# A change to a kernel

A Trainium2 kernel in raw Bass. Each change is traced through the code before it is run; then its result is given, and at the end why.

## The inputs

From the reference program:

~~~python
D_MODEL = 1024
BATCH = 1
SEQ = 256
DEPTH = 2
N_A_LAYERS = DEPTH // 2
N_B_LAYERS = DEPTH - N_A_LAYERS
PLE_DIM = 256
SSM_DIM = D_MODEL
SSM_GROUP_DIM = 16
SSM_GROUPS = SSM_DIM // SSM_GROUP_DIM
SSM_STATE = 64
SSM_CHUNK = 128
N_HEADS = 8
HEAD_DIM = 64
Q_BLOCK = 128
REL_BUCKETS = 32
REL_MAX_EXACT = REL_BUCKETS // 2
REL_MAX_DIST = 128
D_FF = 2816
CONV_WIDTH = 3
NEG_INF = -1e30
EPS = 1e-6
A_HEADS = 8
A_KV_HEADS = 2
A_WIDTH = A_HEADS * HEAD_DIM
A_KV_WIDTH = A_KV_HEADS * HEAD_DIM
IDX_HEADS = 4
IDX_DIM = 64
IDX_SCALE = (IDX_HEADS * IDX_DIM) ** -0.5
TOPK_MAX = 256
POOL_WINDOWS = (2, 4, 8, 16)
POOL_GROUP = 128
POOL_WIDTH = POOL_GROUP * len(POOL_WINDOWS)
EVEN_MIX_WIDTH = A_WIDTH + POOL_WIDTH
EVEN_IN_COLS = A_WIDTH + 2 * A_KV_WIDTH + IDX_HEADS * IDX_DIM + IDX_DIM + IDX_HEADS + POOL_WIDTH
C_HEADS = 16
C_WIDTH = C_HEADS * HEAD_DIM
D_FF_2 = -(-8 * D_MODEL // (3 * 256)) * 256
N_EVEN = (DEPTH + 1) // 2
N_ODD = DEPTH // 2
def setup_inputs(seed=0):
    out = dict(first_inputs(seed))
    for name, value in second_inputs(seed + 1).items():
        if name != "x":
            out[name + "_2"] = value
    return out
def setup_inputs(seed=0):
    import zlib
    import numpy as np
    out = dict(_drawn_inputs(seed))
    spreads = {}
    factors = {'ssm_norm': 3.835,
     'ssm_lambda_re': 8.0,
     'lambda_q1': 3.418,
     'lambda_k1': 4.62,
     'lambda_q2': 2.94,
     'lambda_k2': 4.326,
     'ple_norm': 3.691,
     'ev_q_norm_g_2': 8.0,
     'ev_k_norm_g_2': 8.0}
    for name, (base, spread) in spreads.items():
        noise = np.random.default_rng([zlib.crc32(name.encode()), seed]).standard_normal(out[name].shape)
        drawn = base * np.exp(spread * noise) if base else spread * noise
        out[name] = __import__('jax').numpy.asarray(drawn.astype(out[name].dtype))
    for name, factor in factors.items():
        out[name] = (out[name] * factor).astype(out[name].dtype)
    return out
~~~

## The kernel

This version passes the check below. Parts that the changes do not touch are left out, as marked.

~~~python
import math
from contextlib import ExitStack
import numpy as np
import concourse.bass as bass
from concourse import mybir
P = 128
D = 1024
T = 256
KT = D // P
TT = T // P
FF = 2816
STEPS = FF // (2 * P)
GROUPS, GDIM, STATE = 64, 16, 64
PAIRS = GROUPS // 2
HEADS, HD = 8, 64
# ... lines 16 to 24 left out
SPLIT = 3
# ... lines 26 to 30 left out
START, BANK, N_SLOTS, _u = {}, {}, 0, 0
for _name, _n in STAGES:
    START[_name], BANK[_name] = N_SLOTS, _u
    N_SLOTS += _n
    _u += {"ffn": 2 * STEPS, "ple": 4}.get(_name[:3], _n)
UNITS = ["s5", "ffn0", "ple0", "q", "kv", "diff", "ffn1", "ple1", "even", "mixed", "ffn2",
         "odd", "stick", "ffn3"]
UNIT = {n: i for i, n in enumerate(UNITS)}
SET = dict(s5=1, ffn0=0, ple0=0, q=1, kv=0, diff=1, ffn1=0, ple1=0, even=1, mixed=1,
           ffn2=0, odd=0, stick=1, ffn3=0)
# ... lines 41 to 49 left out
MIX = 15264
# ... lines 51 to 59 left out
def stick_pair(t):
    return STICK_AT.index(t) if t in STICK_AT else None
def heads_at(times, t):
    return [h for h, u in enumerate(times) if u == t]
def normed_at(t):
# ... lines 65 to 71 stand in the diff
            kind, g = order[i][0], int(order[i][1])
            return START[name] + (g if kind == "v" else 4 + 2 * g + (kind == "q"))
    return s
class Count:
    def __init__(self, sem):
        self.sem, self.n, self.i, self.per = sem, 0, None, 0
# ... lines 78 to 80 left out
        self.i, self.per, self.base = i, per, self.n
# ... lines 82 to 84 left out
class Counts:
# ... lines 86 to 91 left out
    def up(self, ins, name):
        c = self.of(name)
        c.n += 1
        ins.then_inc(c.sem, 1)
    def up_and_wait(self, ins, name):
        self.up(ins, name)
        self.eng.wait_ge(self.of(name).sem, self.of(name).value())
# ... lines 99 to 102 left out
    def wait(self, name, k=1):
        c = self.of(name)
        c.n += k
        self.eng.wait_ge(c.sem, c.value())
# ... lines 107 to 113 left out
def program(nc, a, out):
    f32, f32r = mybir.dt.float32, mybir.dt.float32r
    ALU, ACT, AX = mybir.AluOpType, mybir.ActivationFunctionType, mybir.AxisListType
    ctx = ExitStack()
    with ctx:
        def sb(name, shape, dt=f32):
            return ctx.enter_context(nc.sbuf_tensor(name, shape, dt))
        ring = sb("ring", [P, RING, 2048])
        with nc.sbuf_tensor("s5_work", [P, 2, SPLIT, 2048], f32) as s5_work:
            pass
        w_hi = sb("w_hi", [P, SPLIT, 2048], f32r)
        w_lo = sb("w_lo", [P, SPLIT, 2048], f32r)
# ... lines 126 to 131 left out
        with nc.sbuf_tensor("mix_r", [P, MIX], f32r) as mix_r:
            pass
        mix = sb("mix", [P, MIX])
        with nc.sbuf_tensor("s5_cm", [P, 2, 2, PAIRS, 32], f32) as s5_cm:
# ... lines 136 to 138 left out
        acc = ctx.enter_context(nc.psum_tensor("acc", [P, 4, 512], f32))
        up = [ctx.enter_context(nc.psum_tensor(f"up{i}", [P, 2, T], f32)) for i in range(2)]
        side = ctx.enter_context(nc.psum_tensor("side", [P, 2, 512], f32))
        aux = [side[:, i] for i in range(2)]
        eps, neg_lam, sub_g, lam_e = little[:, 0:1], little[:, 1:2], little[:, 2:3], little[:, 3:5]
        def pcol(name, lo=0, n=None):
            s, e = COLS[name]
            return par[:, s + lo:(s + lo + n) if n else e]
        ident, ones = pcol("ident"), pcol("ones")
# ... lines 148 to 150 left out
        def sem(name):
            if name not in sems:
                sems[name] = ctx.enter_context(nc.semaphore(name))
            return sems[name]
# ... lines 155 to 157 left out
        dma = {n: sem(f"dma_{n}") for n in DMAS}
        def carve(*sizes):
            at, views = 0, []
            for shape in sizes:
                n = int(np.prod(shape))
                v = mix[:, at:at + n]
                if len(shape) == 2:
                    v = v.rearrange("p (a b) -> p a b", a=shape[0])
                if len(shape) == 3:
                    v = v.rearrange("p (a b c) -> p a b c", a=shape[0], b=shape[1])
                views.append(v)
                at += n
            assert at <= MIX, at
            return views
# ... lines 172 to 179 left out
        def halves(v, n=32):
# ... lines 181 to 192 left out
        (f_u, f_c, f_gg, f_h, f_pe) = carve((4, 258), (4, T), (2, T), (2, T), (4, T))
        gate_ps, val_ps, h_ps = side[:, 0, 0:T], side[:, 1, 0:T], side[:, 1, T:2 * T]
        (d_k, d_q, d_v, d_bias, d_tmp, d_sq, d_l, d_a, d_at, d_st, d_half) = carve(
            (KT, T), (KT, T), (TT, D), (HEADS, T), (3, 2 * T), (2, 2 * T), (2, 2 * T), (2, T),
            (2, 2 * T), (64,), (P,))
        at = KT * T * 2 + TT * D + HEADS * T + 12 * T + 8 * T + 64 + P
# ... lines 199 to 220 stand in the diff
            return v.rearrange("p (j s) -> p s j", s=2)
        def hi(name):
            return opnd[SET[name]][:, 0]
        def lo(name):
            return opnd[SET[name]][:, 1]
        block = ctx.enter_context(nc.Block())
        @block.sync
        def _(sp):
# ... lines 229 to 239 left out
            def steady(first, turns):
                with sp.Fori(0, turns) as i:
                    for r in range(RING):
                        sp.wait_ge(sem("w_ready"), i * RING + (first - RING + r + 1))
                        load(r, bass.ds(i * RING + (first + r), 1))
            def listed(first, end):
                for s in range(first, end):
# ... lines 247 to 253 stand in the diff
                listed(first, done)
            steady(done, (N_SLOTS - done) // RING)
            listed(N_SLOTS // RING * RING, N_SLOTS)
            c = Counts(sp, sem)
# ... lines 258 to 262 left out
        def _(pool):
# ... lines 264 to 284 left out
            first = START["glu"] + 2
            c.wait("w_hi_ready", first - START["glu"])
            c.wait("w_ready", first)
# ... lines 288 to 291 left out
            def low_parts(first, end):
                cuts = [first] + [s for s in sorted(borders) if first < s < end] + [end]
                for a, b in zip(cuts, cuts[1:]):
                    if a in borders:
                        pool.wait_ge(sem("lo_ready"), KT * (UNIT[borders[a]] + 1))
                    steady(a, b)
            def steady(first, end):
# ... lines 299 to 302 left out
                turns = (end - first) // RING
                with pool.Fori(0, turns) as i:
                    c.enter(i, w_hi_ready=RING, w_ready=RING)
                    for k in range(RING):
                        low_part(first, k)
# ... lines 308 to 314 stand in the diff
                wdt = 2 ** g
                c.up_and_wait(nc.gpsimd.tensor_tensor(dst[:, g:, 16:], src[:, g:, 16:], src[:, g:, 16 - wdt:16 + T - wdt],
                                                      ALU.add), "pool_step")
                src, dst = dst, e_pa if g % 2 == 0 else e_pb
            pool.wait_ge(dma["causal"], 48)
            for g in range(4):
                c.up(nc.gpsimd.tensor_tensor(e_cnt[:, g], e_cnt[:, g], (e_pa if g % 2 else e_pb)[:, g, 16:], ALU.mult),
# ... lines 322 to 328 stand in the diff
            A = nc.scalar.activation
            ahead = [START["glu"]]
            def high_part(s, i=None):
                dyn = 0 if i is None else i
# ... lines 333 to 338 stand in the diff
            def high_parts_to(s):
                while ahead[0] <= min(s, N_SLOTS - 1):
                    high_part(ahead[0])
                    ahead[0] += 1
            def new_operand(name, squares=True):
                for m in range(KT):
                    c.up(A(hi(name)[:, m], x[:, m], ACT.Copy, scale=gain(name, m)), "hi_ready")
                    if squares:
                        c.up(A(sq[:, m], x[:, m], ACT.Square), "sq_ready")
            def from_psum(name, m, src, buf, scale=1.0):
                b = buf[:, m % 2]
                if m >= 2:
                    act.wait_ge(sem("lo_ready"), KT * UNIT[name] + m - 1)
                c.up_and_wait(A(b, src, ACT.Copy, scale=scale), "act_step")
                c.up(A(hi(name)[:, m], b, ACT.Copy), "hi_ready")
            def rms(tokens=False, folded=True):
# ... lines 355 to 359 left out
                c.up_and_wait(A(rstd[:], aux[1][:, 0:T], ACT.Ln, scale=1.0 / ((QUAD if folded else 1) * D), bias=eps),
# ... lines 361 to 384 left out
            def decay(n):
                if n:
                    c.wait("s5_scan", 2)
                src = w[:, 9, 4 * n:4 * n + 4].unsqueeze(2).broadcast_to([P, 4, P - 1])
# ... lines 389 to 459 left out
                act.wait_ge(sem("mm_done"), s + 1)
# ... lines 461 to 502 left out
            def ple(l, ends):
# ... lines 504 to 506 left out
                for g in range(4):
# ... lines 508 to 510 left out
                    high_parts_to(S + g + 4)
                    for m in (2 * g, 2 * g + 1):
                        operand_tile(ends[0], m)
                for name in ends[1:]:
                    new_operand(name, squares=False)
            def residual(name, S, lead=2):
# ... lines 517 to 538 stand in the diff
                b = n % 2
                for e in range(2):
# ... lines 541 to 554 stand in the diff
            pe_operand(0)
            ffn(0, "ple0")
            act.wait_ge(dma["bias_w"], 16)
            act.dma_start(d_bias, a["scratch_toeplitz"]).then_inc(dma["bias_r"], 16)
            ple(0, ["q", "kv"])
            S = START["kvq"]
            high_parts_to(S + 2)
            c.wait("mix_free")
            act.dma_start(d_half, a["halves"]).then_inc(dma["halves"], 16)
            rms(True)
            def diff_square(n):
                if n >= 2:
                    act.wait_ge(sem("qk_ready"), n - 1)
                c.wait("hn_raw")
                c.up(A(d_sq[:, n % 2], d_tmp[:, n % 3], ACT.Square), "hn_sq")
            def diff_root(n):
                c.wait("hn_ssq")
                b = d_sq[:, n % 2]
                c.up_and_wait(A(b, acc[:, 3], ACT.Ln, scale=1.0 / HD, bias=eps), "hn_ln")
                c.up(A(b, b, ACT.Exp, scale=-0.5), "hn_rstd")
            def diff_exps():
                for qb in range(2):
                    c.wait("diff_max")
                    nk = P * (qb + 1)
                    for e in range(2):
                        L = d_l[:, qb].rearrange("p (c k) -> p c k", c=2)[:, e, 0:nk]
                        c.up(A(L, L, ACT.Exp, bias=d_st[:, 40 + 2 * qb + e:41 + 2 * qb + e],
                               accum_out=d_st[:, 44 + 2 * qb + e:45 + 2 * qb + e]), "diff_exps")
            for t in range(2, DIFF_HALVES):
# ... lines 584 to 592 left out
                for h in heads_at(DIFF_PV, t - 2):
                    c.wait("o_ssq")
                    c.up_and_wait(A(d_q[:, h], aux[h % 2][:, T:2 * T], ACT.Ln, scale=1.0 / P, bias=eps), "o_ln")
# ... lines 596 to 604 left out
                for h in heads_at(DIFF_OUT, t):
                    act.wait_ge(sem("mm_done"), S + 1 + DIFF_ORDER.index("q3"))
# ... lines 607 to 612 left out
            ple(1, ["even"])
            S = START["evin"]
            high_parts_to(S + 2)
            c.wait("mix_free")
            act.dma_start(e_half, a["halves"]).then_inc(dma["halves"], 16)
            act.dma_start(e_causal, a["causal"]).then_inc(dma["causal"], 16)
# ... lines 619 to 649 stand in the diff
            c.wait("mix_free")
            act.dma_start(k_mask, a["stickmask"]).then_inc(dma["stickmask"], 16)
            act.dma_start(k_tri, a["tri"]).then_inc(dma["stickmask"], 16)
            rms(True)
            for t in range(STICK_HALVES):
# ... lines 655 to 663 left out
                if p is not None:
                    c.wait("z_abs")
                    b = k_t[:, p % 2]
                    c.up_and_wait(A(b, b, ACT.Exp, scale=-1.0), "act_step")
# ... lines 668 to 675 left out
        def _(dve):
            c = Counts(dve, sem)
            V = nc.vector
            def step(ins):
                c.up_and_wait(ins, "dve_step")
# ... lines 681 to 684 left out
            def low_of(name, m, buf):
                c.wait("hi_ready")
                c.up(V.tensor_tensor(lo(name)[:, m], buf[:, m % 2], hi(name)[:, m].bitcast(f32), ALU.subtract),
                     "lo_ready")
            def over_rms(dst, u):
                c.up_and_wait(V.tensor_tensor(dst, up[u][:], rstd[:].unsqueeze(1).broadcast_to([P, 2, T]), ALU.mult),
                              "up_free")
# ... lines 692 to 720 left out
                dve.wait_ge(sem("mm_done"), START["w_in"] + s + 1)
# ... lines 722 to 818 left out
                    dve.wait_ge(sem("lo_ready"), KT * UNIT["s5"] + m - 1)
# ... lines 820 to 868 left out
                    dve.wait_ge(sem("mm_done"), s + k + 1 if i is None else i * 6 + (s + k + 1))
# ... lines 870 to 920 left out
            def ple(l, ends):
                S = START[f"ple{l}"]
                u0 = BANK[f"ple{l}"]
                c.wait("rstd")
                for g in range(4):
                    b = 2 * (g % 2)
                    dve.wait_ge(sem("mm_done"), S + g + 2)
# ... lines 928 to 932 left out
                    for e in range(2):
                        m = 2 * g + e
                        c.up_and_wait(V.tensor_tensor(x[:, m], x[:, m], f_c[:, b + e], ALU.add), "x_ready")
# ... lines 936 to 941 left out
            def residual(name, S, u0, third=None):
                for g in range(4):
                    dve.wait_ge(sem("mm_done"), S + g + 1)
                    for e in range(2):
                        m = 2 * g + e
                        o = third[:, e * T:e * T + T] if third is not None and g == 2 else up[(u0 + g) % 2][:, e]
                        c.up_and_wait(V.tensor_tensor(x[:, m], x[:, m], o, ALU.add), "x_ready")
                    c.tell("up_free")
                    for e in range(2):
                        low_tile(name, 2 * g + e)
            def values(s, u, dst, n):
                dve.wait_ge(sem("mm_done"), s + 1)
                for t in range(TT):
                    step(V.tensor_scalar(dst[:, t], up[u][:, t, 0:n], tok[:, 2 + t:3 + t], None, ALU.mult))
            def head_raw(n, s, u, tmp):
# ... lines 957 to 974 stand in the diff
                L = lbuf[:, b].rearrange("p (c k) -> p c k", c=2)[:, :, 0:nk]
                c.wait("exps", 2)
                if n >= 2:
                    c.wait("at_ps")
                r = st[:, 48 + 2 * b:50 + 2 * b]
                step(V.reciprocal(r, st[:, 44 + 2 * b:46 + 2 * b]))
# ... lines 981 to 987 left out
                    c.up(V.tensor_scalar(ab[:, 1, 0:nk], L[:, 1], r[:, 1:2], None, ALU.mult), "probs")
                dve.wait_ge(sem("probs"), c.of("probs").value())
# ... lines 990 to 992 left out
            S, u0 = START["kvq"], BANK["kvq"]
# ... lines 994 to 1004 left out
            def diff_normed(n):
# ... lines 1006 to 1008 left out
                dst = (d_k if name[0] == "k" else d_q)[:, 2 * g:2 * g + 2]
# ... lines 1010 to 1013 left out
            def diff_logits(h):
                c.wait("diff_scores")
                for qb in range(2):
                    nk = P * (qb + 1)
                    L = d_l[:, qb].rearrange("p (c k) -> p c k", c=2)[:, :, 0:nk]
                    bias = d_bias[:, h, 0:T] if qb else d_bias[:, h, P:T]
# ... lines 1020 to 1023 left out
            def diff_probs(h):
                if h:
                    c.wait("diff_at_ps")
                for qb in range(2):
                    nk = P * (qb + 1)
                    L = d_l[:, qb].rearrange("p (c k) -> p c k", c=2)[:, :, 0:nk]
# ... lines 1030 to 1036 left out
            for t in range(2, DIFF_HALVES):
# ... lines 1038 to 1051 left out
                for h in heads_at(DIFF_OUT, t):
                    dve.wait_ge(sem("o_norm"), h + 1)
                    c.wait("hi_ready")
# ... lines 1055 to 1060 left out
            S, u0 = START["evin"], BANK["evin"]
            c.wait("rstd_tok")
            dve.wait_ge(sem("mm_done"), S + 1)
# ... lines 1064 to 1069 left out
            def even_normed(n):
                c.wait("hn_rstd")
                src = e_tmp[:, n % 3].rearrange("p (a t) -> p a t", a=2)
                bc = e_sq[:, n % 2].rearrange("p (a t) -> p a t", a=2)
                if n == 0:
                    c.up_and_wait(V.scalar_tensor_tensor(e_k, src[:, 0], pcol("evqk", 0, 1), bc[:, 0],
                                                         ALU.mult, ALU.mult), "qk_ready")
                else:
# ... lines 1078 to 1094 stand in the diff
                    step(V.max(e_m8, sc))
                    step(V.match_replace(sc, e_m8, sc, TAKEN))
                    if r in between:
                        between[r]()
                step(V.tensor_scalar(sc, sc, TAKEN / 2, NEG, ALU.is_gt, ALU.mult))
# ... lines 1100 to 1132 stand in the diff
            c.wait("rstd_tok")
            c.wait("rstd")
            def stick_projection(i):
                kind, g, u = STICK_ORDER[i][0], int(STICK_ORDER[i][1]), (u0 + i) % 2
# ... lines 1137 to 1139 left out
                else:
                    dve.wait_ge(sem("mm_done"), S + i + 1)
# ... lines 1142 to 1144 left out
            mask = k_mask.unsqueeze(1).broadcast_to([P, 2, 384])
# ... lines 1146 to 1175 left out
        def _(pe):
            c = Counts(pe, sem)
            MM = nc.tensor.matmul
            used = [0]
            def slot_ready(s, i=None):
                pe.wait_ge(sem("w_ready"), s + 1 if i is None else i * 6 + (s + 1))
            def bank(i=None, loop_uses=0):
                u = used[0]
                used[0] += 1
                if u >= 2:
                    pe.wait_ge(sem("up_free"), u - 1 if i is None else i * 4 + (u - 1))
                return up[u % 2]
# ... lines 1188 to 1207 left out
            def between(k, fold, tokens):
                if fold and k == 0:
                    all_sums()
                if tokens and k == 3:
                    token_rstd(tokens)
            def up_slot(name, s, i=None, fresh=False, sums=False, fold=False, tokens=0):
                slot_ready(s, i)
                o = bank(i)
                w_h, w_l = weights_hi(s), weights_lo(s)
                for k in range(KT):
                    if fresh:
                        c.wait("hi_ready")
                        c.wait("lo_ready")
                    for m in range(2):
                        w = slice((2 * k + m) * P, (2 * k + m + 1) * P)
                        ins = three(o[:, m], w_h[:, w], w_l[:, w], hi(name)[:, k], lo(name)[:, k],
                                    k == 0 and m == 0, k == KT - 1)
                    if sums and k == KT // 2 - 1:
                        square_sums(0)
                    between(k, fold, tokens)
                c.up(ins, "mm_done")
                if sums:
                    square_sums(1)
# ... lines 1231 to 1237 stand in the diff
                        c.wait("hi_ready")
                        c.wait("lo_ready")
# ... lines 1240 to 1247 stand in the diff
                o = bank()
                b = s % SPLIT
                for k in range(KT):
                    if fresh:
                        c.wait("hi_ready")
                        c.wait("lo_ready")
# ... lines 1254 to 1339 left out
            def s5_out(n):
                M, b = n // 2, n % 2
                def bank(i):
                    return side[:, M % 2, i * T:i * T + T]
# ... lines 1344 to 1349 left out
                for k, v in enumerate((s_pc[:, n % 2, 0], s_pc[:, n % 2, 1], s_ps[:, n % 2, 0], s_ps[:, n % 2, 1])):
# ... lines 1351 to 1353 left out
                    for i in range(2):
                        for odd in range(2):
                            for e in range(2):
# ... lines 1357 to 1360 left out
                                ins = MM(o, s5_cm[:, r, 1 - odd, pair], rhs, start=False, stop=(k == 3),
                                         tile_position=(0, 32 * q), skip_group_check=True)
# ... lines 1363 to 1426 left out
            def ple(l):
                S = START[f"ple{l}"]
                assert used[0] == BANK[f"ple{l}"]
                c.wait("pe_ready", 2)
                ins = down_slot(S, 6, True, True, added=8 * (1 + 3 * l))
# ... lines 1432 to 1458 stand in the diff
            assert used[0] == BANK["kvq"]
            def diff_half(i, half, o):
                b, kind = (S + i) % SPLIT, DIFF_ORDER[i][0]
                name = "q" if kind == "q" else "kv"
                if DIFF_ORDER[i] == "k0" and half == 0:
                    c.wait("hi_ready", KT)
                    c.wait("lo_ready", KT)
                for k in range(4 * half, 4 * half + 4):
                    if i == 0:
                        c.wait("hi_ready")
                        c.wait("lo_ready")
                    for m in range(2):
                        first, last = k == 0 and m == 0, k == KT - 1
# ... lines 1472 to 1492 left out
                pe.wait_ge(sem("qk_ready"), 1 + DIFF_NORMED.index(DIFF_ORDER.index(f"k{h // 2}")))
# ... lines 1494 to 1508 left out
            def diff_values(h):
# ... lines 1510 to 1515 left out
                o, v, at = aux[h % 2], d_v[:, :, h * P:(h + 1) * P], d_at[:, h % 2]
                MM(o[:, 0:T], v[:, 0], at[:, 0:T], start=True, stop=False, skip_group_check=True)
                c.up(MM(o[:, P:T], v[:, 1], at[:, T:T + P], start=False, stop=True, skip_group_check=True), "diff_pv")
            wo = START["wo"]
            fill = {24: [(0, range(4))], 25: [(1, range(4))], 26: [(0, [4]), (1, [4])],
                    27: [(0, [5]), (1, [5]), (2, range(4))], 28: [(2, [4, 5]), (0, [6]), (1, [6]), (2, [6])],
                    29: [(0, [7]), (1, [7]), (2, [7])]}
            banks = {}
# ... lines 1524 to 1549 left out
            up_slot("diff", wo + 3)
            ffn(1, "ffn1")
            ple(1)
# ... lines 1553 to 1623 stand in the diff
            def stick_half(i, half, o):
                b, token = (S + i) % SPLIT, STICK_ORDER[i][0] == "v"
                for k in range(4 * half, 4 * half + 4):
                    if i == 0:
                        c.wait("hi_ready")
                        c.wait("lo_ready")
                    for m in range(2):
                        first, last = k == 0 and m == 0, k == KT - 1
# ... lines 1632 to 1645 left out
            def stick_logits(p):
                pe.wait_ge(sem("stick_qkv"), 1 + STICK_ORDER.index(f"q{p // 2}"))
# ... lines 1648 to 1665 left out
            def stick_values(p):
# ... lines 1667 to 1669 left out
                    pe.wait_ge(sem("hi_ready"), KT * UNIT["stick"] + p - 1)
                for q in range(2):
                    for e in range(2):
                        h, r = 2 * p + e, HD * e
                        ins = MM(aux[p % 2][r:r + HD, q * P:T], k_v[:, q, h * HD:(h + 1) * HD],
                                 k_a[:, p % 2, 384 * e + q * T:384 * e + T + q * P], start=(q == 0), stop=(q == 1),
                                 tile_position=(0, r), skip_group_check=True)
                c.up(ins, "stick_pv")
            out = START["out"]
            fill = {24: [(0, range(4))], 25: [(0, range(4, 6)), (1, range(2))], 26: [(1, range(2, 6))],
                    28: [(0, [6]), (1, [6])], 29: [(0, [7]), (1, [7])]}
            banks = {}
# ... lines 1682 to 1723 left out
    glu = i["ssm_w_glu"][0]
# ... lines 1725 to 1822 left out
~~~

## The check

Each version is built for the chip and then run in the instruction-level simulator with its race detector on. The run must end, and the outputs must be finite and agree with the reference within bounds. A version can fail by a data race, a semaphore race, a deadlock, NaN or inf, wrong values, a read of memory that it has not written, or a refusal by the build. The simulator fills memory that was never written with NaN and refuses most reads of bytes that still belong to an earlier tile.

## Change 1, to the kernel above

~~~diff
--- before.py
+++ after.py
@@ -65,7 +65,13 @@
     return [n for n, i in enumerate(DIFF_NORMED) if 2 * i == t]
 def stats_at(t):
     return [n for n, i in enumerate(DIFF_NORMED) if 2 * i + (3 if n == 0 else 2) == t]
+EVEN_ORDER = [0, 1, 2, 5, 6, 3, 4]
+EVEN_STEPS = 13
+MIXED_ORDER = [4, 5, 6, 7, 0, 1, 2, 3]
 def streamed(s):
+    i = s - START["evin"]
+    if 0 <= i < len(EVEN_ORDER):
+        return START["evin"] + EVEN_ORDER[i]
     for name, order in (("kvq", DIFF_ORDER), ("qkv", STICK_ORDER)):
         i = s - START[name]
         if 0 <= i < len(order):
@@ -199,22 +205,18 @@
         d_row = d_a.rearrange("p a b -> p (a b)")[0:HEADS, 0:384]
         d_oh = d_sq.rearrange("p a b -> p (a b)")[0:33, 0:384 + HEADS]
         (e_v, e_k, e_q, e_pl, e_tmp, e_sq, e_l, e_a, e_at, e_mask, e_causal, e_w, e_rel, e_st, e_m8,
-         e_out, e_cnt, e_pw, e_half, e_u, e_pa) = carve(
+         e_cnt, e_pw, e_half, e_u, e_pa, e_pb) = carve(
             (TT, P), (T,), (4, T), (3, T), (3, 2 * T), (2, 2 * T), (2, 2 * T), (2, 2 * T), (4, 2 * T),
-            (2, T), (2, T), (TT, 4), (T,), (64,), (8,), (2, T), (4, T), (4, P), (P,),
-            (4, 16 + T), (4, 16 + T))
-        at = 256 + 256 + 4 * T + 3 * T + 5 * 2 * T
-        e_sq_r = mix_r[:, at:at + 4 * T].rearrange("p (a b) -> p a b", a=2)
-        at += 2 * 2 * T
-        e_half_r = mix_r[:, at:at + P]
-        e_pb = e_tmp.rearrange("p a b -> p (a b)")[:, 0:4 * (16 + T)].rearrange("p (a b) -> p a b", a=4)
+            (2, T), (2, T), (TT, 4), (T,), (64,), (8,), (4, T), (4, P), (P,),
+            (4, 16 + T), (4, 16 + T), (4, 16 + T))
         (k_k, k_q, k_v, k_mask, k_tri, k_z, k_t, k_b, k_a, k_out) = carve(
             (KT, T), (KT, T), (TT, D), (384,), (P,), (3, 768), (2, 768), (2, 768), (2, 768), (2, T))
-        last_hi, last_lo = mix_r[:, 0:2048], mix_r[:, 3 * 2048:4 * 2048]
+        last_hi = {START["wo"] + 3: mix_r[:, 0:2048], START["evout"] + 3: mix_r[:, 512:2560]}
+        last_lo = {START["wo"] + 3: mix_r[:, 6144:8192], START["evout"] + 3: mix_r[:, 2560:4608]}
         def weights_hi(s):
-            return last_hi if s == START["wo"] + 3 else w_hi[:, s % SPLIT]
+            return last_hi[s] if s in last_hi else w_hi[:, s % SPLIT]
         def weights_lo(s):
-            return last_lo if s == START["wo"] + 3 else w_lo[:, s % SPLIT]
+            return last_lo[s] if s in last_lo else w_lo[:, s % SPLIT]
         def heads(v):
             return v.rearrange("p (e q) -> p e q", e=2)
         def by_parity(v):
@@ -247,7 +249,7 @@
                     sp.wait_ge(sem("w_ready"), s - RING + 1)
                     load(s % RING, slice(streamed(s), streamed(s) + 1))
             done = RING
-            for name in ("kvq", "qkv"):
+            for name in ("kvq", "evin", "qkv"):
                 first = START[name] // RING * RING
                 steady(done, (first - done) // RING)
                 done = first + 3 * RING
@@ -308,7 +310,7 @@
                     c.leave(turns)
                 for s in range(first + turns * RING, end):
                     low_part(s)
-            low_parts(START["glu"] + SPLIT, START["evout"] + SPLIT)
+            low_parts(START["glu"] + SPLIT, START["evout"])
             c.wait("pool_in", 2)
             src, dst = e_u, e_pb
             for g in range(4):
@@ -322,7 +324,7 @@
                      "pool_step")
             pool.wait_ge(sem("pool_step"), c.of("pool_step").value())
             c.up(nc.gpsimd.tensor_tensor(e_cnt, e_cnt, e_u[:, :, 16:], ALU.subtract), "pooled")
-            low_parts(START["evout"] + SPLIT, N_SLOTS)
+            low_parts(START["evout"], N_SLOTS)
         @block.scalar
         def _(act):
             c = Counts(act, sem)
@@ -333,6 +335,8 @@
                 act.wait_ge(ring_full[s % RING], dyn * 16 + 16 * (s // RING + 1))
                 if s == START["wo"] + 3:
                     act.wait_ge(sem("diff_scores"), HEADS)
+                elif s == START["evout"] + 3:
+                    act.wait_ge(sem("scores"), 8)
                 elif s >= START["glu"] + SPLIT:
                     act.wait_ge(sem("mm_done"), dyn * RING + (s - SPLIT + 1))
                 c.up(A(weights_hi(s), ring[:, s % RING], ACT.Copy), "w_hi_ready")
@@ -517,22 +521,6 @@
                 for m in range(KT):
                     high_parts_to(S + m // 2 + (3 if m >= 6 else lead))
                     operand_tile(name, m)
-            def head_norms(n, count, raw, sqb, sq_r, first, banks):
-                if n < count:
-                    if n >= 2:
-                        act.wait_ge(sem("qk_ready"), first + n - 1)
-                    c.wait("hn_raw")
-                    c.up_and_wait(A(sqb[:, n % 2], raw[:, n % 3], ACT.Square), "act_step")
-                    if n:
-                        act.wait_ge(sem("hn_ssq"), first + n)
-                    c.up(A(sq_r[:, 0], sqb[:, n % 2], ACT.Copy), "hn_sq")
-                if 1 <= n <= count:
-                    b = sqb[:, (n - 1) % 2]
-                    c.wait("hn_ssq")
-                    dve_read = sem("hn_lo")
-                    act.wait_ge(dve_read, n)
-                    c.up_and_wait(A(b, banks[(n - 1) % 2], ACT.Ln, scale=1.0 / HD, bias=eps), "hn_ln")
-                    c.up(A(b, b, ACT.Exp, scale=-0.5), "hn_rstd")
             def softmax_exp(n, lbuf, st):
                 nk = P * (n % 2 + 1)
                 c.wait("neg_max")
@@ -541,14 +529,6 @@
                     L = lbuf[:, b].rearrange("p (c k) -> p c k", c=2)[:, e, 0:nk]
                     c.up(A(L, L, ACT.Exp, bias=st[:, 40 + 2 * b + e:41 + 2 * b + e],
                            accum_out=st[:, 44 + 2 * b + e:45 + 2 * b + e]), "exps")
-            def attn_copy(n, at, per):
-                nk = n % 2 + 1
-                c.wait("at_ps")
-                src = up[n % 2][:].rearrange("p a t -> p (a t)").rearrange("p (j k q) -> p j k q", j=per, k=4 // per)
-                for j in range(per):
-                    t = (n // 2) % 2
-                    dst = at[:, per * t + j].rearrange("p (k q) -> p k q", k=2)[:, 0:nk, (n % 2) * P:(n % 2) * P + P]
-                    c.up(A(dst, src[:, j, 0:nk], ACT.Copy), "at_sb")
             act.dma_start(f_pe[:, 0:2], a["p0"]).then_inc(dma["pe0"], 16)
             c.wait("bias_sb")
             act.dma_start(a["scratch"], d_row.unsqueeze(1).broadcast_to([HEADS, P, 384])).then_inc(dma["bias_w"], 16)
@@ -619,31 +599,60 @@
             act.dma_start(e_cnt, a["count"]).then_inc(dma["causal"], 16)
             act.dma_start(e_pw, a["pool_w"]).then_inc(dma["causal"], 16)
             rms(True)
-            e_relu = e_at.rearrange("p a b -> p (a b)").rearrange("p (q h k) -> p q h k", q=2, h=4)
-            for n in range(3 + 1):
-                high_parts_to(S + (3, 5, 6, 8)[n])
-                if n in (1, 2):
-                    nk = P * n
-                    c.wait("idx_ps")
-                    c.up(A(e_relu[:, n - 1, :, 0:nk], acc[:, 0:4, 0:nk], ACT.Relu), "idx_relu")
-                if n == 0:
-                    act.wait_ge(dma["halves"], 32)
-                    c.up(A(e_half_r, e_half, ACT.Copy), "half_r")
-                head_norms(n, 3, e_tmp, e_sq, e_sq_r, 8, [aux[0], aux[1]])
+            def even_square(n):
+                if n >= 2:
+                    act.wait_ge(sem("qk_ready"), 8 + n - 1)
+                c.wait("hn_raw")
+                c.up(A(e_sq[:, n % 2], e_tmp[:, n % 3], ACT.Square), "hn_sq")
+            def even_root(n):
+                c.wait("hn_ssq")
+                b = e_sq[:, n % 2]
+                c.up_and_wait(A(b, aux[n % 2], ACT.Ln, scale=1.0 / HD, bias=eps), "hn_ln")
+                c.up(A(b, b, ACT.Exp, scale=-0.5), "hn_rstd")
+            def index_relu(qb):
+                c.wait("idx_ps")
+                scores = acc[:, 0:4, 0:P * (qb + 1)]
+                c.up(A(scores, scores, ACT.Relu), "idx_relu")
+            def even_probs_copy(n):
+                h, qb = n // 2, n % 2
+                c.wait("at_ps")
+                if h >= 2:
+                    act.wait_ge(sem("pv"), h - 1)
+                for e in range(2):
+                    dst = e_at[:, 2 * (h % 2) + e].rearrange("p (k q) -> p k q", k=2)[:, 0:qb + 1, qb * P:qb * P + P]
+                    src = acc[:, 2, e * T:e * T + T].rearrange("p (k q) -> p k q", k=2)[:, 0:qb + 1]
+                    c.up(A(dst, src, ACT.Copy), "at_sb")
+            high_parts_to(S + 3)
+            even_square(0)
+            high_parts_to(S + 4)
+            even_root(0)
+            index_relu(0)
+            high_parts_to(S + 5)
+            index_relu(1)
+            high_parts_to(S + 8)
+            even_square(1)
+            even_root(1)
+            even_square(2)
             high_parts_to(S + 9)
-            for n in range(8 + 5):
-                if 3 <= n < 11:
-                    attn_copy(n - 3, e_at, 2)
+            for n in range(EVEN_STEPS):
+                if n == 3:
+                    c.wait("pool_ps", 4)
+                    for m in range(4):
+                        c.up(A(hi("mixed")[:, 4 + m], up[(BANK["evout"] + m // 2) % 2][:, m % 2], ACT.Copy,
+                               scale=pcol("pscale", m, 1)), "hi_ready")
+                if 2 <= n < 10:
+                    even_probs_copy(n - 2)
                 if n < 8:
                     softmax_exp(n, e_l, e_st)
-                if n >= 6 and n % 2 == 0:
+                if n == 1:
+                    even_root(2)
+                if n >= 5 and n % 2:
+                    h = (n - 5) // 2
                     c.wait("pv")
-                    h = n // 2 - 3
-                    from_psum("mixed", h, aux[h % 2][:, 0:T], e_out)
-            for m in range(4):
-                c.wait("pool_ps")
-                from_psum("mixed", 4 + m, acc[:, m, 0:T], e_out, pcol("pscale", m, 1))
-            residual("ffn2", START["evout"])
+                    c.up(A(hi("mixed")[:, h], aux[h % 2][:, 0:T], ACT.Copy), "hi_ready")
+                if n == 9:
+                    high_parts_to(S + 10)
+            residual("ffn2", START["evout"], lead=3)
             ffn(2, "odd")
             S = START["qkv"]
             high_parts_to(S + 2)
@@ -957,18 +966,6 @@
                 dve.wait_ge(sem("mm_done"), s + 1)
                 over_rms(tmp[:, n % 3].rearrange("p (a t) -> p a t", a=2), u)
                 c.tell("hn_raw")
-            def head_low(n, sqb, sq_r):
-                dve.wait_ge(sem("hn_sq"), 8 + n + 1)
-                c.up(V.tensor_tensor(sq_r[:, 1], sqb[:, n % 2], sq_r[:, 0].bitcast(f32), ALU.subtract), "hn_lo")
-            def softmax_head(n, lbuf, st, bias):
-                nk = P * (n % 2 + 1)
-                b = n % 2
-                L = lbuf[:, b].rearrange("p (c k) -> p c k", c=2)[:, :, 0:nk]
-                c.wait("scores")
-                S2 = acc[:, 2 * b:2 * b + 2, 0:nk]
-                c.up_and_wait(V.scalar_tensor_tensor(L, S2, HD ** -0.5, bias.unsqueeze(1).broadcast_to([P, 2, nk]),
-                                                     ALU.mult, ALU.add), "scores_read")
-                c.up(V.tensor_reduce(st[:, 40 + 2 * b:42 + 2 * b], L, AX.X, ALU.max, negate=True), "neg_max")
             def softmax_tail(n, lbuf, abuf, st, diff):
                 nk = P * (n % 2 + 1)
                 b = n % 2
@@ -1078,17 +1075,20 @@
                     c.up_and_wait(V.scalar_tensor_tensor(e_q[:, 2 * n - 2:2 * n], src, pcol("evqk", 1, 1), bc,
                                                          ALU.mult, ALU.mult), "qk_ready")
             def pooled_slot(g):
-                dve.wait_ge(sem("mm_done"), S + 6 + g)
-                over_rms(e_u[:, 2 * g:2 * g + 2, 16:], (u0 + 5 + g) % 2)
+                dve.wait_ge(sem("mm_done"), S + 4 + g)
+                over_rms(e_u[:, 2 * g:2 * g + 2, 16:], (u0 + 3 + g) % 2)
                 c.tell("pool_in")
-            e_relu = e_at.rearrange("p a b -> p (a b)").rearrange("p (q h k) -> p q h k", q=2, h=4)
             def index(qb, between):
                 nk = P * (qb + 1)
                 sc = e_mask[:, qb, 0:nk]
                 c.wait("idx_relu")
                 for h in range(4):
-                    step(V.scalar_tensor_tensor(sc, e_relu[:, qb, h, 0:nk], e_w[:, qb, h:h + 1],
-                                                sc if h else e_causal[:, qb, 0:nk], ALU.mult, ALU.add))
+                    ins = V.scalar_tensor_tensor(sc, acc[:, h, 0:nk], e_w[:, qb, h:h + 1],
+                                                 sc if h else e_causal[:, qb, 0:nk], ALU.mult, ALU.add)
+                    if h < 3:
+                        step(ins)
+                    else:
+                        c.up_and_wait(ins, "idx_read")
                 if -1 in between:
                     between[-1]()
                 for r in range(SEL // 8):
@@ -1100,33 +1100,46 @@
                 step(V.tensor_tensor(sc, sc, e_causal[:, qb, 0:nk], ALU.add))
             def raw(n, s):
                 head_raw(n, S + s, (u0 + s) % 2, e_tmp)
-            def low(n):
-                head_low(n, e_sq, e_sq_r)
+            def even_logits(n):
+                nk, b = P * (n % 2 + 1), n % 2
+                L = e_l[:, b].rearrange("p (c k) -> p c k", c=2)[:, :, 0:nk]
+                mask = e_mask[:, b, 0:nk]
+                c.wait("scores")
+                c.up_and_wait(V.scalar_tensor_tensor(L, acc[:, 0:2, 0:nk], HD ** -0.5,
+                                                     mask.unsqueeze(1).broadcast_to([P, 2, nk]), ALU.mult, ALU.add),
+                              "scores_read")
+                c.up(V.tensor_reduce(e_st[:, 40 + 2 * b:42 + 2 * b], L, AX.X, ALU.max, negate=True), "neg_max")
             raw(0, 1)
             step(V.tensor_copy(e_pl[:, 0], e_tmp[:, 0, T:2 * T]))
-            low(0)
-            for b in (e_u, e_pa):
+            for b in (e_u, e_pa, e_pb):
                 step(V.memset(b[:, :, 0:16], 0.0))
             dve.wait_ge(sem("mm_done"), S + 3)
             over_rms(e_pl[:, 1:3], (u0 + 2) % 2)
             c.tell("idx_ready")
             dve.wait_ge(dma["causal"], 48)
-            index(0, {4: lambda: raw(1, 3), 7: lambda: low(1)})
-            even_normed(0)
-            index(1, {-1: lambda: raw(2, 4), 1: lambda: low(2), 3: lambda: even_normed(1), 5: lambda: pooled_slot(0)})
-            even_normed(2)
-            step(V.memset(e_pb[:, :, 0:16], 0.0))
-            pooled_slot(1)
-            for n in range(8 + 4):
+            index(0, {-1: lambda: even_normed(0), 2: lambda: pooled_slot(0)})
+            index(1, {0: lambda: pooled_slot(1), 4: lambda: raw(1, 5)})
+            even_normed(1)
+            raw(2, 6)
+            for n in range(EVEN_STEPS):
                 if n < 8:
-                    softmax_head(n, e_l, e_st, e_mask[:, n % 2, 0:P * (n % 2 + 1)])
+                    even_logits(n)
                 if 1 <= n <= 8:
                     softmax_tail(n - 1, e_l, e_a, e_st, False)
-                if n >= 7 and n % 2:
-                    low_of("mixed", (n - 7) // 2, e_out)
-            for m in range(3, KT):
-                low_of("mixed", m, e_out)
-            residual("ffn2", START["evout"], BANK["evout"])
+                if n == 2:
+                    even_normed(2)
+                if n in (3, 4):
+                    c.wait("hi_ready", 2)
+                    for m in (2 * n - 6, 2 * n - 5):
+                        c.up(V.scalar_tensor_tensor(lo("mixed")[:, 4 + m], up[(BANK["evout"] + m // 2) % 2][:, m % 2],
+                                                    pcol("pscale", m, 1), hi("mixed")[:, 4 + m].bitcast(f32),
+                                                    ALU.mult, ALU.subtract), "lo_ready")
+                if n >= 6 and n % 2 == 0:
+                    h = (n - 6) // 2
+                    c.wait("hi_ready")
+                    c.up(V.tensor_tensor(lo("mixed")[:, h], aux[h % 2][:, 0:T], hi("mixed")[:, h].bitcast(f32),
+                                         ALU.subtract), "lo_ready")
+            residual("ffn2", START["evout"], BANK["evout"], acc[:, 3])
             ffn(2, "odd")
             c.tell("mix_free")
             S, u0 = START["qkv"], BANK["qkv"]
@@ -1231,7 +1244,7 @@
             def begin_slot(s):
                 slot_ready(s)
                 return bank()
-            def slot_part(name, s, o, ks, fresh=True):
+            def slot_part(name, s, o, ks, fresh=True, order=range(KT)):
                 b = s % SPLIT
                 for k in ks:
                     if fresh:
@@ -1240,8 +1253,8 @@
                     for m in range(2):
                         w = slice((2 * k + m) * P, (2 * k + m + 1) * P)
                         ins = three(o[:, m], w_hi[:, b, w], w_lo[:, b, w], hi(name)[:, k], lo(name)[:, k],
-                                    k == 0 and m == 0, k == KT - 1)
-                if ks[-1] == KT - 1:
+                                    k == order[0] and m == 0, k == order[-1])
+                if ks[-1] == order[-1]:
                     c.up(ins, "mm_done")
             def token_slot(name, s, fresh=False, fold=False, tokens=0):
                 slot_ready(s)
@@ -1432,27 +1445,6 @@
                 c.up(ins, "mm_done")
                 for g in range(4):
                     up_slot(f"ple{l}", S + g + 1, fresh=(g == 0), sums=(g == 0), fold=(g == 1))
-            def head_stats(n, sq_r, half_r, banks):
-                c.wait("hn_sq")
-                c.wait("hn_lo")
-                if n >= 2:
-                    c.wait("hn_ln")
-                MM(banks[n % 2], half_r, sq_r[:, 0], start=True, stop=False, skip_group_check=True)
-                c.up(MM(banks[n % 2], half_r, sq_r[:, 1], start=False, stop=True, skip_group_check=True), "hn_ssq")
-            def transposes(n, abuf, per):
-                nk = n % 2 + 1
-                c.wait("probs")
-                if n >= 2:
-                    c.wait("at_sb", per)
-                for j in range(per):
-                    for k in range(nk):
-                        o = 4 // per * j + k
-                        ins = nc.tensor.transpose(up[n % 2][:, o // 2, (o % 2) * P:(o % 2 + 1) * P],
-                                                  abuf[:, n % 2, j * T + k * P:j * T + (k + 1) * P], ident)
-                c.up(ins, "at_ps")
-            def head_values(h, o, v, at, rows):
-                MM(o[:, 0:T], v[:, 0], at[:, 0:T], start=True, stop=False, skip_group_check=True)
-                return MM(o[:, P:T], v[:, 1], at[:, T + P:2 * T], start=False, stop=True, skip_group_check=True)
             ffn(0, "ffn0")
             ple(0)
             S = START["kvq"]
@@ -1553,71 +1545,95 @@
             S = START["evin"]
             assert used[0] == BANK["evin"]
             token_slot("even", S, fresh=True)
-            banks = [aux[0], aux[1]]
             up_slot("even", S + 1, fold=True, tokens=3)
-            up_slot("even", S + 2)
-            c.wait("half_r")
-            head_stats(0, e_sq_r, e_half_r, banks)
+            def even_stats(n):
+                c.wait("hn_sq")
+                if n == 0:
+                    pe.wait_ge(dma["halves"], 32)
+                if n == 2:
+                    c.wait("hn_ln")
+                c.up(MM(aux[n % 2], e_half, e_sq[:, n % 2], start=True, stop=True, skip_group_check=True), "hn_ssq")
             def index_scores(qb):
-                c.wait("idx_relu" if qb else "idx_ready")
+                c.wait("idx_read" if qb else "idx_ready")
                 for h in range(4):
                     r = slice(HD * (h % 2), HD * (h % 2) + HD)
                     ins = MM(acc[:, h, 0:P * (qb + 1)],
                              e_pl[r, 1 + h // 2, qb * P:(qb + 1) * P], e_pl[r, 0, 0:P * (qb + 1)],
                              start=True, stop=True)
                 c.up(ins, "idx_ps")
-            index_scores(0)
-            up_slot("even", S + 3)
-            index_scores(1)
-            up_slot("even", S + 4)
-            head_stats(1, e_sq_r, e_half_r, banks)
+            def even_slot(i, cut, between):
+                o = begin_slot(S + i)
+                slot_part("even", S + i, o, range(cut), fresh=False)
+                between()
+                slot_part("even", S + i, o, range(cut, KT), fresh=False)
+            even_slot(2, 4, lambda: even_stats(0))
+            even_slot(3, 2, lambda: index_scores(0))
+            even_slot(4, 2, lambda: index_scores(1))
             up_slot("even", S + 5)
-            up_slot("even", S + 6)
-            head_stats(2, e_sq_r, e_half_r, banks)
-            c.wait("hn_ln", 2)
-            c.wait("idx_relu")
-            c.wait("qk_ready", 3)
-            pe.wait_ge(sem("up_free"), BANK["evout"])
+            even_slot(6, 4, lambda: even_stats(1))
             def even_scores(n):
                 h, qb = n // 2, n % 2
-                if n >= 2:
-                    c.wait("scores_read")
+                if n in (0, 4):
+                    pe.wait_ge(sem("qk_ready"), 8 + 2 + n // 4)
+                c.wait("scores_read" if n else "idx_read")
                 for e in range(2):
                     r = slice(HD * e, HD * e + HD)
-                    ins = MM(acc[:, 2 * (n % 2) + e, 0:P * (qb + 1)], e_q[r, h, qb * P:(qb + 1) * P],
+                    ins = MM(acc[:, e, 0:P * (qb + 1)], e_q[r, h, qb * P:(qb + 1) * P],
                              e_k[r, 0:P * (qb + 1)], start=True, stop=True)
                 c.up(ins, "scores")
-            for n in range(8 + 4):
+            def even_transposes(n):
+                c.wait("probs")
+                if n:
+                    c.wait("at_sb", 2)
+                for e in range(2):
+                    for k in range(n % 2 + 1):
+                        ins = nc.tensor.transpose(acc[:, 2, e * T + k * P:e * T + k * P + P],
+                                                  e_a[:, n % 2, e * T + k * P:e * T + (k + 1) * P], ident)
+                c.up(ins, "at_ps")
+            def even_values(h):
+                pe.wait_ge(sem("at_sb"), 4 * (h + 1))
+                if h == 0:
+                    c.wait("hn_ln", 2)
+                if h >= 2:
+                    pe.wait_ge(sem("hi_ready"), KT * UNIT["mixed"] + 4 + h - 1)
+                    pe.wait_ge(sem("lo_ready"), KT * UNIT["mixed"] + 4 + h - 1)
+                for e in range(2):
+                    v = aux[h % 2][HD * e:HD * e + HD]
+                    at = e_at[:, 2 * (h % 2) + e]
+                    MM(v[:, 0:T], e_v[:, 0, HD * e:HD * e + HD], at[:, 0:T], start=True, stop=False,
+                       tile_position=(0, HD * e), skip_group_check=True)
+                    ins = MM(v[:, P:T], e_v[:, 1, HD * e:HD * e + HD], at[:, T + P:2 * T], start=False, stop=True,
+                             tile_position=(0, HD * e), skip_group_check=True)
+                c.up(ins, "pv")
+            out = START["evout"]
+            fill = {4: [(0, [4, 5])], 5: [(0, [6, 7])], 6: [(1, [4, 5])], 7: [(1, [6, 7])], 8: [(0, [0]), (1, [0])],
+                    9: [(2, [4, 5, 6, 7])], 10: [(0, [1]), (1, [1]), (2, [0, 1])], 11: [(0, [2]), (1, [2]), (2, [2])],
+                    12: [(0, [3]), (1, [3]), (2, [3])]}
+            for n in range(EVEN_STEPS):
                 if n < 8:
                     even_scores(n)
-                if 3 <= n < 11:
-                    transposes(n - 3, e_a, 2)
-                if n == 11:
-                    c.wait("at_sb", 4)
-                    o = begin_slot(START["evout"])
-                    slot_part("mixed", START["evout"], o, range(2))
-                if n >= 5 and n % 2:
-                    h = (n - 5) // 2
-                    pe.wait_ge(sem("at_sb"), 4 * (h + 1))
-                    if h >= 2:
-                        pe.wait_ge(sem("hi_ready"), KT * UNIT["mixed"] + h - 1)
-                    for e in range(2):
-                        v = aux[h % 2][HD * e:HD * e + HD]
-                        at = e_at[:, 2 * (h % 2) + e]
-                        MM(v[:, 0:T], e_v[:, 0, HD * e:HD * e + HD], at[:, 0:T], start=True, stop=False,
-                           tile_position=(0, HD * e), skip_group_check=True)
-                        ins = MM(v[:, P:T], e_v[:, 1, HD * e:HD * e + HD], at[:, T + P:2 * T], start=False, stop=True,
-                                 tile_position=(0, HD * e), skip_group_check=True)
-                    c.up(ins, "pv")
-                if n == 9:
-                    c.wait("scores_read", 2)
+                for g, ks in fill.get(n, []):
+                    if ks[0] == 4:
+                        slot_ready(out + g)
+                        if g < 2:
+                            pe.wait_ge(sem("lo_ready"), KT * UNIT["mixed"] + 2 * g + 2)
+                        if g == 2:
+                            used[0] += 1
+                            banks.append(acc[:, 3].rearrange("p (a t) -> p a t", a=2))
+                    slot_part("mixed", out + g, banks[g], ks, fresh=(g == 0), order=MIXED_ORDER)
+                if n == 0:
+                    even_stats(2)
+                if 2 <= n < 10:
+                    even_transposes(n - 2)
+                if 4 <= n <= 10 and n % 2 == 0:
+                    even_values((n - 4) // 2)
+                if n == 2:
+                    banks = [bank(), bank()]
                     c.wait("pooled")
                     for m in range(4):
-                        c.up(MM(acc[:, m, 0:T], e_pw[:, m], e_cnt[:, m], start=True, stop=True), "pool_ps")
-            S = START["evout"]
-            slot_part("mixed", S, o, range(2, KT))
-            for g in range(1, 4):
-                up_slot("mixed", S + g)
+                        c.up(MM(banks[m // 2][:, m % 2], e_pw[:, m], e_cnt[:, m], start=True, stop=True,
+                                skip_group_check=True), "pool_ps")
+            up_slot("mixed", out + 3)
             ffn(2, "ffn2")
             S = START["qkv"]
             assert used[0] == BANK["qkv"]
~~~

### Trace

1. Hunks in order.
 - `EVEN_ORDER`, `EVEN_STEPS`, `MIXED_ORDER` are added, and `streamed` permutes the evin slots.
 - The `mix` carve drops `e_out`, makes `e_pb` its own buffer and drops the f32r views. `last_hi`/`last_lo` become dicts with an entry for evout+3.
 - The SP listed ranges gain "evin".
 - Pool breaks its `low_parts` at evout instead of evout+3.
 - ACT waits `scores` >= 8 for evout+3. `head_norms` and `attn_copy` give way to `even_square`, `even_root`, `index_relu` (in place in `acc`) and `even_probs_copy`.
 - DVE gets `even_logits`, new `idx_read`, moved pooled slots, direct lo of "mixed", and `acc[:, 3]` as third residual bank.
 - PE gets `order`, `even_slot`, single-bank transposes in `acc[:, 2]` and a `fill` table.

2. Space in `mix`, in fp32 elements: 256, 512, 1536 (`e_q`), 2304 (`e_pl`), 3840 (`e_tmp`), 4864 (`e_sq`), 5888, 6912, 8960 (`e_at`), 9472, 9984, 9992, 10248, 10312, 10320, 11344 (`e_cnt`), 11856, 11984, 13072, 14160, 15248. That is below `MIX` = 15264, so the assert holds.

3. Weight order. Slots S+3, S+4 now stream columns 5, 6 (pool), and S+5, S+6 stream 3, 4 (q). DVE uses `S + 4 + g` with bank `u0 + 3 + g`, and `raw(1, 5)`, `raw(2, 6)`. Up banks are freed in the order 0, 1, 2, 3, 4, 5, 6, matching PE's `up_free` >= u-1. SP: `done = first + 3 * RING` covers kvq's 12 slots, so RING is at least 5 or 6; 7 evin slots fit. evin to qkv is 7+4+33 = 44 slots, so the ranges do not overlap.

4. Does evout+3 overwrite live data? `last_hi` is 512:2560 (`e_q`, `e_pl`, start of `e_tmp`), and `last_lo` is 2560:4608 (rest of `e_tmp`, part of `e_sq`). ACT waits `scores` >= 8, so every read of `e_q` is done. The fifth score waited `qk_ready` >= 11, so `even_normed(2)` has read `e_tmp` and `e_sq`. Pool follows through `w_hi_ready`. `e_k` at 256:512 is outside. In ffn2, `f_u` and its neighbours alias this range, but the DVE residual waits `mm_done` for evout+3 first.

5. Pool's low parts. If evout+3 fell inside a `Fori` body, `weights_lo` would be `last_lo` on every turn. The borders and the head of `steady` are left out (288 to 291, 299 to 302), so this is not settled here. A border at ffn2 would leave four slots, fewer than one turn.

6. Projections, checked for a deadlock.
 - ACT's S+3 needs `mm_done` S+1, and `even_square(0)` needs raw(0,1).
 - PE slot 2 stops at k=4 for stats 0. Slot 3 runs two k, then `idx_ready`, which needs only slot 2.
 - ACT's S+4 needs slot 1. `even_root(0)` precedes `index_relu(0)`, and DVE's `even_normed(0)` comes after `idx_read`.
 - PE slot 4 then waits `idx_read` 1, available. ACT's S+8 needs `mm_done` S+6; slot 5 needs bank u0+3, freed by `pooled_slot(0)`.
 - Slot 6 needs bank u0+4, freed at r=0 of index(1). Stats 1 needs raw(1,5) at r=4, which needs slot 5 only. raw(2,6) needs slot 6, finished after stats 1.
 No cycle.

7. In-place ReLU in `acc`: PE's second index scores wait `idx_read`, incremented by DVE's fourth read. `even_scores(0)` takes `idx_read` 2. PSUM access by ACT and DVE is fp32, and each DVE instruction has one PSUM tensor, so the operands are legal.

8. Stats banks. The old PE waits on `hn_lo` go; is `aux[0]` safe? `hn_sq` 3 is incremented after `even_root(1)`, so both Lns are past. The PE count of `hn_ln` inherited from the hidden diff part might be low. Even so, `even_values(0)` waits `at_sb` >= 4, whose copies come at ACT n=2, 3, after `even_root(2)` at n=1. That closes both banks. `e_half` is guarded by `dma["halves"]` >= 32.

9. Attention, first trips.
 - PE n=0 needs `qk_ready` 10; n=1 to 7 need `scores_read` n.
 - DVE n=1 does tail 0; PE n=2 transposes 0 into `acc[:, 2]`, ACT n=2 copies.
 - PE n=3 waits `at_sb` 2. PE n=4 needs `qk_ready` 11, from DVE n=2, after ACT's n=1 root.
 - `even_logits(2)` overwrites `e_l[0]` only after tail 0 on DVE, ended by the `probs` wait. `e_a` is protected by `c.wait("at_ps")`, with transposes n-2 issued at PE step n.
 - `e_at` reuse: `pv` >= h-1.

10. Pool matmuls use `up[(u0+7)%2]` and the next, after `bank()` waits up to u0+7 (raw 2). The Trainium skill's PSUM page says that `first_mm` clears bits, not data, over the bank. The second T columns therefore keep the first result. evout slot 0 at n=4 would overwrite them, but `lo_ready` base+2 is awaited, and slot 1 at n=6 awaits base+4. DVE's `lo` waits `hi_ready` first, so ACT has finished reading too and no two engines meet in one bank.

11. Operand set: "even" and "mixed" share `opnd[1]`. ACT's first "mixed" write at n=3 follows its `mm_done` >= S+7 wait for S+9. DVE passed the same value in raw(2,6). Both are after slot 6.

12. Order of tiles. ACT makes 4 to 7, then 0 to 3, DVE the same (n=3: 0,1; n=4: 2,3), and PE consumes 4,5,6,7,0,1,2,3. Each of the slots 0 to 2 gets all eight k in `fill`. `start` is at k=4, m=0, and the m=1 half finds cleared bits and overwrites. `mm_done` fires at k=3, all in n=12, in slot order.

13. Late trips. PE n=8 needs lo base+5: `pv` 1 at PE n=4, ACT n=5, DVE n=6. `even_values(2)` needs the same. n=10 needs base+6 from DVE n=8, n=11 base+7 from DVE n=10. At n=12 PE needs base+8: `pv` 4 from PE n=10, ACT n=11, DVE n=12. All are produced without PE's later steps. ACT's S+10 at n=9 needs eight scores, given at PE n=7.

14. Residual. evout+3 is use u0+10 and waits `up_free` u0+9, told by g=0 and g=1. Before g=1's tell, DVE's `low_tile` for m=0, 1 needs only `lead=3`, already satisfied at evout+3. For m=2, ACT's evout+4 needs `mm_done` evout+2, done at n=12. g=2 reads `acc[:, 3]` and still tells, so ffn2's counts stay right. `acc[:, 3]` was last read by the index pass, already awaited through `idx_read`.

15. Pool's `e_pb` pad is zeroed by DVE with `e_u` and `e_pa` before `pool_in`. Pool reaches that work after the low part of S+6, whose high part ACT makes before the loop, and evout's low parts follow `pooled`. PE waits `pooled` at n=2 and `slot_ready(out)` only at n=4, so this agrees.

16. Weighing: no printed line gives a race, a cycle, a wrong tile or an unwritten read. The riskiest new access is the evout+3 weights over `e_q`, `e_tmp` and `e_sq`, closed by `act.wait_ge(sem("scores"), 8)`. The remaining doubt is Pool's hidden loop split around evout+3. The forecast is a pass.

Verdict before the run: it passes the check (chance of passing: 77 in 100).

### Result

The version passed the check. It also gave the right result on a Trainium2 chip.

## Why change 1 passed

A near version failed with a data race:

~~~text
PsumBankConflict: PSUM bank conflict (core 0): Activation READ(up1) and the earlier PE WRITE(up1) both use PSUM bank 5, partitions 0-31, and nothing orders them: the earlier instruction is PE instruction #5865 and engine Activation is only synchronized with PE instructions through #5864.
Prior Instruction I-10076 :  PE Matmult out=[dt.float32@up1_set+256:[[512, 128], [1, 256]]] in=[dt.float32@mix_set+10576:[[15264, 128], [1, 256]], dt.float32@mix_set+11472:[[15264, 128], [1, 128]]] start_tensor_calc=True stop_tensor_calc=True tile_size=(128, 128) tile_position=(0, 0)  update:S[pool_ps]++1
[cut]
~~~

From that version to this one:

~~~diff
--- before.py
+++ after.py
@@ -637,6 +637,6 @@
             for n in range(EVEN_STEPS):
                 if n == 3:
+                    c.wait("pool_ps", 4)
                     for m in range(4):
-                        c.wait("pool_ps")
                         c.up(A(hi("mixed")[:, 4 + m], up[(BANK["evout"] + m // 2) % 2][:, m % 2], ACT.Copy,
                                scale=pcol("pscale", m, 1)), "hi_ready")
@@ -1130,6 +1130,6 @@
                     even_normed(2)
                 if n in (3, 4):
+                    c.wait("hi_ready", 2)
                     for m in (2 * n - 6, 2 * n - 5):
-                        c.wait("hi_ready")
                         c.up(V.scalar_tensor_tensor(lo("mixed")[:, 4 + m], up[(BANK["evout"] + m // 2) % 2][:, m % 2],
                                                     pcol("pscale", m, 1), hi("mixed")[:, 4 + m].bitcast(f32),
@@ -1616,4 +1616,6 @@
                     if ks[0] == 4:
                         slot_ready(out + g)
+                        if g < 2:
+                            pe.wait_ge(sem("lo_ready"), KT * UNIT["mixed"] + 2 * g + 2)
                         if g == 2:
                             used[0] += 1
~~~

The tightest place is the pool projection. Four matmuls put tiles m = 0..3 into two `up` banks, two tiles per bank. ACT copies them to `hi("mixed")`, DVE forms `lo`, and PE then reuses both banks for output slots.

The near version took `c.wait("pool_ps")` inside ACT's loop. ACT could therefore read m = 0 while PE wrote m = 1 in the same bank. The message shows exactly this: I-10076 writes `up1_set+256`, the second half, from weights at 11472, which is `e_pw` at 11344 plus 128, so m = 1. Activation was ordered only through PE #5864, one before #5865. The rule is bank × quadrant, not address; the message applies it, and the PSUM skill page says disjoint columns of one bank still collide. `c.wait("pool_ps", 4)` removes that pair.

The other two edits are of the same kind. `c.wait("hi_ready", 2)` keeps DVE off a bank that ACT is still reading. `pe.wait_ge(sem("lo_ready"), KT * UNIT["mixed"] + 2 * g + 2)` keeps PE from overwriting the first bank when only the first of its two tiles has been taken; for g = 1 the fresh waits of slot 0 at n = 4 and 5 have already covered all four tiles. The near run stopped at the PE and ACT pair; these two pairs alone: not run.

The trace in hindsight. The forecast was right. Steps 10 and 12 to 14 carried it, but step 10 never quoted `c.wait("pool_ps", 4)`, the line that orders PE's pool writes before ACT's reads. It closed with "no two engines meet in one bank" from the later `lo_ready` and `hi_ready` waits only.

Step 10 is false in "The second T columns therefore keep the first result": m = 0 lies in the first T columns, and those keep its result when m = 1 starts; the second T columns hold m = 1.

The carve total, 15248, recounts correctly. Step 5 rested on left-out Pool lines, and step 8 left the inherited `hn_ln` count open; the pass shows that neither broke this run. Step 16 named the weight overlay as riskiest, although its guard is plain.

To carry over. When a change packs two tiles into one PSUM bank and quadrant and hands them on tile by tile, check that every two accesses to it by different engines are ordered, whichever tiles they touch, at the first write, the first read and the reuse, because disjoint columns do not prevent a collision.
